# A change to a kernel

A Trainium2 kernel in raw Bass. Each change is traced through the code before it is run; then its result is given, and at the end why.

## The inputs

From the reference program:

~~~python
D_MODEL = 1024
BATCH = 1
SEQ = 256
DEPTH = 1
GRID_W = 64
CTX_LEN = 256
RET_HEADS = 8
RET_QK_DIM = 128
RET_V_DIM = 256
RET_QK = RET_HEADS * RET_QK_DIM
RET_V = RET_HEADS * RET_V_DIM
RET_CHUNK = 128
ROPE_BASE = 10000.0
CONV_DIM = D_MODEL
CONV_WIDTH = 31
N_BRANCHES = 2
N_GROUPS = 4
EXPERTS_PER_GROUP = 8
N_EXPERTS = N_GROUPS * EXPERTS_PER_GROUP
EXPERT_TOP_K = 2
EXPERT_FF = 512
LN_EPS = 1e-5
ALPHA = (2.0 * DEPTH) ** 0.25
BETA = (8.0 * DEPTH) ** -0.25
Q_OFF = 0
K_OFF = Q_OFF + RET_QK
V_OFF = K_OFF + RET_QK
G_OFF = V_OFF + RET_V
GLU_OFF = G_OFF + RET_V
GATE_OFF = GLU_OFF + 2 * CONV_DIM
IN_COLS = GATE_OFF + N_BRANCHES * D_MODEL
EPS = 1e-6
CHUNK = 128
GM_GROUPS = 8
GM_GROUP_DIM = 64
GM_WIDTH = GM_GROUPS * GM_GROUP_DIM
WINDOW = 128
Q_HEADS = 8
KV_HEADS = 2
Q_PER_KV = Q_HEADS // KV_HEADS
HEAD_DIM = 64
ATTN_WIDTH = Q_HEADS * HEAD_DIM
KV_WIDTH = KV_HEADS * HEAD_DIM
REL_BUCKETS = 32
REL_MAX_EXACT = REL_BUCKETS // 2
REL_MAX_DIST = 128
TOP_K = 2
def setup_inputs(seed=0):
    out = dict(first_inputs(seed))
    for name, value in second_inputs(seed + 1).items():
        if name != "x":
            out[name + "_2"] = value
    return out
def setup_inputs(seed=0):
    import zlib
    import numpy as np
    out = dict(_drawn_inputs(seed))
    spreads = {}
    factors = {'b_ada': 6.688,
     'b_in': 5.553,
     'conv_dw_b': 8.0,
     'conv_ln_g': 26.888,
     'conv_ln_b': 50.034,
     'b_conv_out': 39.945,
     'b_mix_out': 13.141,
     'b_router_grp': 23.813,
     'b_router_exp': 27.188,
     'ln2_b': 2.965,
     'attn_norm_g_2': 3.647,
     'gm_v_norm_g_2': 31.41,
     'gm_b_spatial_2': 20.75,
     'attn_sinks_2': 34.176,
     'router_group_b_2': 26.672,
     'router_expert_b_2': 31.264,
     'ln1_b': 3.247,
     'ffn_norm_g_2': 8.0,
     'router_group_w_2': 3.119,
     'router_expert_w_2': 3.538,
     'expert_w_gate_2': 2.738}
    for name, (base, spread) in spreads.items():
        noise = np.random.default_rng([zlib.crc32(name.encode()), seed]).standard_normal(out[name].shape)
        drawn = base * np.exp(spread * noise) if base else spread * noise
        out[name] = __import__('jax').numpy.asarray(drawn.astype(out[name].dtype))
    for name, factor in factors.items():
        out[name] = (out[name] * factor).astype(out[name].dtype)
    return out
~~~

## The kernel

This version passes the check below. Parts that the changes do not touch are left out, as marked.

~~~python
from contextlib import ExitStack
import numpy as np
import concourse.bass as bass
from concourse import mybir
F32 = mybir.dt.float32
ALU = mybir.AluOpType
ACT = mybir.ActivationFunctionType
AX = mybir.AxisListType
P = 128
D = 1024
L = 256
DT = D // P
LT = L // P
HEADS, DV = 8, 256
TAPS = 31
HALO = TAPS // 2
# ... lines 17 to 41 left out
    for kind in kinds:
# ... lines 43 to 67 left out
CCOLS, NC = columns(("ident", 128), ("ones", 128), ("pick", 9), ("cos", 256), ("sin", 256), ("dpos", 512),
# ... lines 69 to 76 left out
def make_jobs():
    jobs, loads, dense = [], [], 0
# ... lines 79 to 90 left out
    def experts(n):
        for e in range(EXPERTS[n] - 1):
            for q in range(3):
                jobs.append(dict(src=f"moe{n}", b=3 * e + q, kind="moe", half=0, w=len(loads), i=len(jobs)))
# ... lines 95 to 101 stand in the diff
    for n, (phase, parts) in enumerate(order):
        for src, count, kinds in parts:
            first = sum(x["src"] == src for x in loads)
# ... lines 105 to 111 stand in the diff
                    loads.append(dict(src=src, b=b, bay=3 if (src, b) == ("ret", 3) else bay_of(phase)))
        experts(n)
    last_of = {j["w"]: j["i"] for j in jobs}
    pieces = [w for w, x in enumerate(loads) if x["src"] == "piece"]
    last_of |= {w: last_of[pieces[-1]] for w in pieces}
    for w, x in enumerate(loads):
        before = [v for v in range(w) if loads[v]["bay"] == x["bay"]]
# ... lines 119 to 122 left out
def build(nc, a):
    jobs, J, loads, last_of = make_jobs()
    first_of_moe = [J[f"moe{n}", 0, 0] for n in range(2)]
    with ExitStack() as ctx:
# ... lines 127 to 136 left out
        uT = sb("uT", [P, DT, L])
        RA = sb("RA", [P, 2 * DT, L])
        KQ = sb("KQ", [P, 2 * DT, L])
        kT, qT = KQ[:, 0:DT, :], KQ[:, DT:2 * DT, :]
        Kc = sb("Kc", [P, DT, L])
        Vc = sb("Vc", [P, 2 * DT, L])
        V = sb("V", [P, 2 * DT, L])
        biasr = sb("biasr", [P, 2, 512])
        ZC = sb("ZC", [P, DT * (L + 2 * HALO) + DT * L])
        zpad = ZC[:, 0:DT * (L + 2 * HALO)].rearrange("p (a n) -> p a n", a=DT)
        conv = ZC[:, DT * (L + 2 * HALO):].rearrange("p (a n) -> p a n", a=DT)
        extra = sb("extra", [P, 7 * 512])
        small = sb("small", [P, 7, 1024])
        raw, Eqd, Eqb, Ddec, kw, Pc, Ph = (small[:, i, :].rearrange("p (a n) -> p a n", a=4) for i in range(7))
# ... lines 151 to 163 left out
        rs = sb("rs", [P, L])
        rt = biasr[:, :, :].rearrange("p a n -> p (a n)")
        def flat(t):
            return t[:, :, :].rearrange("p a n -> p (a n)")
# ... lines 168 to 180 left out
        dead = const[:, CCOLS["cos"]:CCOLS["cos"] + 2560]
# ... lines 182 to 187 left out
        ys, S = mw[:, 0:512], mw[:, 512:768]
# ... lines 189 to 218 left out
        ctxT, ucT = RA[:, 0:DT], RA[:, DT:2 * DT]
# ... lines 220 to 230 left out
        raw2 = rawf.rearrange("p (a n) -> p a n", a=LT)
        PP = [ctx.enter_context(nc.psum_tensor(f"PP{i}", [P, 4, L], F32)) for i in range(2)]
        MB = [ctx.enter_context(nc.psum_tensor(f"MB{i}", [P, 2, L], F32)) for i in range(4)]
        held = J["mix", 0, 0]["pair"]
        assert held == J["out2", 0, 0]["pair"]
        bank = [flat(PP[(held + i // 2) % 2])[:, 512 * (i % 2):512 * (i % 2 + 1)] for i in range(4)]
# ... lines 237 to 248 left out
        PPt = [p[:, :, :].rearrange("p a n -> p (a n)").rearrange("p (a n) -> p a n", a=LT) for p in PP]
# ... lines 250 to 257 left out
        ORDER, _ = columns(("key", 13), ("rank", 13), ("ids", 13), ("offs", 16), ("base", 16), ("cap", 16))
# ... lines 259 to 275 left out
        dve_own, act_own = sem("dve_own"), sem("act_own")
# ... lines 277 to 280 left out
        sums_made, seventh, seven_kept = sem("sums_made"), sem("seventh"), sem("seven_kept")
        bias_full = [sem("bias_full0"), sem("bias_full1")]
        dec_arg, dec_ready, eq_ready, sc_ps, p_sb, pc_sb, o_ps, o_kept = (sem(n) for n in (
            "dec_arg", "dec_ready", "eq_ready", "sc_ps", "p_sb", "pc_sb", "o_ps", "o_kept"))
        var_ready, std_ready, g_silu, ret_ready, ret_turned, ret_kept = (sem(n) for n in (
            "var_ready", "std_ready", "g_silu", "ret_ready", "ret_turned", "ret_kept"))
        mix_in = sem("mix_in")
        LN = {k: sem(f"ln_{k}") for k in ("in", "mean", "centred", "squared", "squares", "summed", "rooted", "divided", "out_a", "out_v")}
# ... lines 289 to 307 left out
        def out_wait(eng):
            ln_wait(eng, "out_a", 1)
            ln_wait(eng, "out_v", 1)
        def ln_say(eng, ins, step, value):
            ins.then_inc(LN[step], 1)
            ln_wait(eng, step, value)
        def w_wait(eng, w):
            eng.wait_ge(w_full[loads[w]["bay"]], (32 if loads[w]["bay"] >= 7 else 16) * (loads[w]["nth"] + 1))
        def tail_bays(n):
            return TAILS[f"moe{n}"]
        piece = [w for w, x in enumerate(loads) if x["src"] == "piece"]
# ... lines 319 to 336 stand in the diff
        bias_step = flat(sT)[:, 0:L]
        ret_halves = [[[retT[:, 8 * j + 4 * k:8 * j + 4 * k + 4, P * t:P * (t + 1)] for k in range(2)] for t in range(LT)] for j in range(2)]
        ret_homes = ([four(extra[:, 2048 + 512 * i:2560 + 512 * i]) for i in range(3)] + [four(dead[:, 2048:2560])] +
                     [four(flat(KQ)[:, 2048 + 512 * i:2560 + 512 * i]) for i in range(4)])
        ret_sums = [ret_homes[4 * j:4 * j + 4] for j in range(2)]
        ORDER_OF_SUMS = ([("u", q) for q in range(5)] + [("w", i, q) for i in range(G7) for q in range(5)] + [("s", q) for q in range(4)] +
                         [("w", i, q, 0) for i in range(G7, S7 + 2) for q in range(4)] +
# ... lines 344 to 350 stand in the diff
            src, b = SEVEN[i]
            return J[src, 2 * b + 1 if src == "ret" else b, 0]
        def seven_wait(eng, i, p):
            if p == 6:
                eng.wait_ge(job_done, seven_job(i)["i"] + 1)
# ... lines 356 to 373 stand in the diff
            eng.wait_ge(job_done, j["i"] + 1)
        class Own:
# ... lines 376 to 390 left out
        def _(sp):
            expert = [None]
            def load(w):
                x = loads[w]
                if x["prev"] is not None:
                    sp.wait_ge(job_done, last_of[x["prev"]] + 1)
                s = a["w_" + x["src"]]
                bay = bays[x["bay"]]
                block = s[x["b"]]
                if x["src"] == "moe1" and x["b"] >= 3 * FIXED:
                    step = x["b"] // 3
                    if x["b"] % 3 == 0:
                        if step == FIXED:
                            sp.wait_ge(moe[1]["items_ready"], 2)
                        expert[0] = sp.value_load(tab[0:1, 40 + step:41 + step], min_val=0, max_val=EXPERTS[1] - 1)
                    block = s[bass.ds(3 * expert[0] + x["b"] % 3, 1)].rearrange("a p n -> p (a n)")
                if x["bay"] >= 7:
                    sp.dma_start(bay[0], block[:, 0:bay[2]]).then_inc(w_full[x["bay"]], 16)
                    sp.dma_start(bay[1], block[:, bay[2]:BLK]).then_inc(w_full[x["bay"]], 16)
                    return
                sp.dma_start(bay[:, 0:s.shape[2]], block).then_inc(w_full[x["bay"]], 16)
            PARTS = (("wg_full", None, "gate_done"), ("wu_full", "wu_rest", "up_done"), ("wd_full", "wd_rest", "down_done"))
            def last_experts(n):
# ... lines 414 to 418 left out
                sp.wait_ge(job_done, max(last_of[w] for w in range(end) if loads[w]["bay"] in own) + 1)
# ... lines 420 to 449 left out
            load(9)
            job_wait(sp, J["glu", 2, 0])
            sp.dma_start(ctxT, a["ctxT"]).then_inc(ld_c, 16)
            for w in range(10, at[0]):
# ... lines 454 to 462 stand in the diff
                    job_wait(sp, J["ret", 3, 0])
                elif loads[w]["bay"] == 5:
                    sp.wait_ge(ret_turned, 6)
                elif loads[w]["bay"] == 6:
                    job_wait(sp, J["cout", 1, 0])
# ... lines 468 to 478 left out
            for w in range(at[2], at[3]):
                bay = loads[w]["bay"] if w <= at[2] + SPARE else None
                if bay == 7:
                    job_wait(sp, J["gates2", 3, 0])
                elif bay == 3:
                    sp.wait_ge(b2["b_ps"], 2)
                elif bay == 6:
                    job_wait(sp, J["pa", 0, 1])
                elif bay == 5:
                    job_wait(sp, J["out2", 1, 0])
# ... lines 489 to 498 left out
        def _(pool):
# ... lines 500 to 506 left out
            job_wait(pool, J["glu", 0, 0])
# ... lines 508 to 510 left out
            for n in range(14):
                if n >= 2:
                    pool.wait_ge(seven_kept, 7 * (n + 1))
                pool.dma_start(biasr[:, n % 2, :], a["bias_rows"][:, n * 512:(n + 1) * 512].partition_broadcast(P)
                               ).then_inc(bias_full[n % 2], 16)
            job_wait(pool, J["moe0", SPARE_USES[-1], 0])
# ... lines 517 to 525 left out
            job_wait(pool, J["gates2", 3, 0])
# ... lines 527 to 532 left out
        def _(act):
# ... lines 534 to 549 left out
            for b in range(4):
                j = J["glu", b, 0]
                job_wait(act, j)
                act.wait_ge(ld_vec, 16)
                if b >= 2:
                    kept = J["glu", b - 2, 0]
                    act.wait_ge(pair_free[kept["pair"]], kept["use"] + 1)
# ... lines 557 to 563 left out
            def raw_copy(r, src, b, bias):
                j = J[src, b, 0]
                job_wait(act, j)
                if r:
                    act.wait_ge(rope_done, r)
                else:
                    last = J["glu", 3, 0]
                    act.wait_ge(pair_free[last["pair"]], last["use"] + 1)
# ... lines 572 to 581 left out
            for b in range(2):
                act.wait_ge(seven_kept, 7 * (b + 1))
# ... lines 584 to 625 left out
            for b in range(4):
# ... lines 627 to 630 left out
                act.wait_ge(seven_kept, 7 * (G7 + b + 1))
                nc.scalar.activation(gate_raw[b % 2], gate_raw[b % 2], ACT.Silu).then_inc(g_silu, 1)
# ... lines 633 to 635 left out
            for b in range(4):
                act.wait_ge(seven_kept, 7 * (S7 + b + 1))
                gate = gates_t[:, :, 512 * b:512 * (b + 1)]
                nc.scalar.activation(gate, gate, ACT.Sigmoid).then_inc(g_silu, 1)
            for half in range(2):
                ln_wait(act, "centred", half + 1)
                h = slice(4 * half, 4 * half + 4)
                nc.scalar.activation(SQ1[:, h, :], conv[:, h, :], ACT.Square).then_inc(LN["squared"], 1)
            nc.scalar.activation(warm, cst("eps", 1), ACT.Sqrt)
            ln_wait(act, "summed", 1)
            nc.scalar.activation(rs[:, :], MB[1][:, 0, :], ACT.Sqrt, bias=cst("eps", 2)[:, 0:1]).then_inc(LN["rooted"], 1)
# ... lines 647 to 656 left out
            def route_and_experts(n):
# ... lines 658 to 724 left out
                job_wait(act, J[f"moe{n}", 0, 0])
# ... lines 726 to 736 left out
                for k in range(E - 1):
                    if k:
                        job_wait(act, J[f"moe{n}", 3 * k, 0])
# ... lines 740 to 762 left out
                    for nth, (w, kind, _) in enumerate(steps[k + 1] if k + 2 < E else [(WINDOWS[n], "M", 0)]):
                        place = 32 + k + 1 if nth else k + 1
                        at = act.value_load(tab[0:1, place:place + 1], min_val=0, max_val=512)
                        if nth == 0:
# ... lines 767 to 770 left out
                            job_wait(act, J[f"moe{n}", 3 * k + 1, 0])
# ... lines 772 to 811 left out
            nc.scalar.activation(rs[:, :], MB[3][:, 0, :], ACT.Sqrt, bias=cst("eps", 2)[:, 1:2]).then_inc(n2["rooted"], 1)
            def copy_job(src, out, func, b=0, **kw):
                j = J[src, b, 0]
                job_wait(act, j)
# ... lines 816 to 821 left out
            nc.scalar.activation(rs[:, 0:2], rs[:, 0:2], ACT.Sqrt).then_inc(b2["vstd"], 1)
            j = J["kv2", 0, 0]
            job_wait(act, j)
# ... lines 825 to 842 left out
            nc.scalar.activation(Kct[:, 1, 512:1024], acc[1][1], ACT.Copy, scale=r_("rd")[:, 1:2]).then_inc(fin["scaled"], 1)
            act.wait_ge(fin["scaled"], 2)
# ... lines 845 to 851 stand in the diff
                W, out, kind = W_of(j), PP[j["pair"]], j["kind"]
                if kind == "ada":
                    for k in range(DT):
                        at, late = 32 * (k % 4), j["b"] - 4
                        ins = pe.matmul(out[at:at + 32, 0:2, :].rearrange("p a n -> p (a n)"), sT[:, k, 8 - late:40 - late],
                                        W[:, k * 512:(k + 1) * 512], start=k < 4 and late == 0, stop=k >= 4 and late == 7,
                                        tile_position=(0, at))
                elif kind in ("cm8", "cm8c", "cm4"):
                    K = {"cm4": 4}.get(kind, 8)
                    X = {"cm8": {"mix": m_first, "out2": mT, "u2": yT}.get(j["src"], uT), "cm8c": ucT,
                         "cm4": {"pa": conv[:, 4:8], "pb": Eqd}.get(j["src"])}[kind]
                    width = 4096 // K
                    order = (0, 2, 1, 3) if between is not None else range(4)
                    for nth, c in enumerate(order):
                        at = c * P + (512 * j["half"] if K == 4 else 0)
                        for k in range(K):
                            ins = pe.matmul(out[:, c, :], W[:, k * width + at:k * width + at + P], X[:, k, :],
                                            start=k == 0, stop=k == K - 1)
                            if between is not None and nth == 3 and k == 4:
                                between(4)
                        if between is not None:
# ... lines 873 to 882 stand in the diff
                                            stop=k == DT - 1)
                elif kind == "kv":
                    for k in range(DT):
                        pe.matmul(out[:, 0, :], W[:, k * 256:k * 256 + P], uT[:, k, :], start=k == 0, stop=k == DT - 1)
                    for t in range(LT):
                        for k in range(DT):
                            ins = pe.matmul(out[:, 2, t * P:(t + 1) * P], uT[:, k, t * P:(t + 1) * P],
                                            W[:, k * 256 + P:(k + 1) * 256], start=k == 0, stop=k == DT - 1)
                if between is None:
                    ins.then_inc(job_done, 1)
# ... lines 893 to 895 left out
            def deep_job(j, X, ahead_of):
                W, out = W_of(j), PP[j["pair"]]
                if j["use"]:
                    pe.wait_ge(pair_free[j["pair"]], j["use"])
# ... lines 900 to 906 left out
            def first_ada(b):
                j = J["ada", b, 0]
                w_wait(pe, j["w"])
# ... lines 910 to 920 left out
            def glu_piece(q, b, part=(0, 1)):
                if b == 0:
                    w_wait(pe, piece[q])
# ... lines 924 to 963 left out
            pe.matmul(flat(MB[0])[0:QH, 0:384], rel, hot, start=True, stop=True).then_inc(b2["relb_ps"], 1)
# ... lines 965 to 967 left out
            def seven_products(i):
                B11, _, _, B22 = quarters(i)
                made = len(u_sums) + 5 * i
                for p, (x, q, y, sums) in enumerate(((u_sums[0], None, B11, 1), (u_sums[1], None, B22, 2), (lat1, 0, None, made + 1),
# ... lines 972 to 974 left out
                    if p == 0:
                        w_wait(pe, seven_job(i)["w"])
                    pe.wait_ge(sums_made, sums)
                    if n >= 4:
                        pe.wait_ge(seven_kept, n - 3)
                    if y is None:
                        y = sum_at(i, q)
                    for t in range(LT):
                        for k in range(4):
                            if SEVEN[i][0] == "k":
                                ins = pe.matmul(MB[(n + 2) % 4][:, t, :], y[:, k, t * P:(t + 1) * P], x[:, k, :], start=k == 0, stop=k == 3)
                            else:
                                ins = pe.matmul(MB[(n + 2) % 4][:, t, :], x[:, k, t * P:(t + 1) * P], y[:, k, :], start=k == 0, stop=k == 3)
# ... lines 988 to 1011 stand in the diff
                            y = sum_at(i, WEIGHTS_OF[p], j)
                        for k in range(4):
                            ins = pe.matmul(gate_bank(7 * (i - G7) + p), x[:, k, :], y[:, k, :], start=j == 0 and k == 0,
                                            stop=j == parts[-1] and k == 3)
                        if p == 6:
# ... lines 1017 to 1022 stand in the diff
                    pe.wait_ge(pc_sb, h)
                else:
                    pe.wait_ge(rope_done, 4)
                    pe.wait_ge(seven_kept, 40)
# ... lines 1027 to 1030 left out
            def mix_head(h):
# ... lines 1032 to 1035 left out
                else:
                    pe.wait_ge(seven_kept, 42)
# ... lines 1038 to 1068 left out
                    pe.matmul(spare[:, 0:P], ident, ones, start=True, stop=True)
            def mean_of_sums(ready, out, done):
# ... lines 1071 to 1080 stand in the diff
                for k in range(4 * half, 4 * half + 4):
# ... lines 1082 to 1090 stand in the diff
                first = J[src, 0, 0]
                def half_ready(v):
                    if v == 1:
                        w_wait(pe, first["w"])
                    pe.wait_ge(*((ret_kept, 4 + v) if n == 0 else (b2["m_ready"], v)))
                ahead = {0: lambda: half_ready(1), 4: lambda: half_ready(2)}
                if n == 0:
                    ahead[3] = lambda: turn_mixed(1)
                deep_job(first, m_first if n == 0 else mT, ahead)
                if n == 0:
                    pe.wait_ge(m["wr_ready"], 1)
                    pe.matmul(MB[0][:, 0, 0:72], ones, wsum, start=True, stop=True).then_inc(sums_ps, 1)
                j, raw_at = J[src, 1, 0], PP[J[src, 0, 0]["pair"]]
# ... lines 1104 to 1114 left out
                def between(nth):
# ... lines 1116 to 1145 left out
            def route_and_experts(n):
# ... lines 1147 to 1261 left out
                for k in range(E - 1):
# ... lines 1263 to 1265 left out
                    w_wait(pe, jg["w"])
# ... lines 1267 to 1280 left out
                    w_wait(pe, ju["w"])
# ... lines 1282 to 1313 left out
                    w_wait(pe, jd["w"])
# ... lines 1315 to 1382 left out
            w_wait(pe, J["u2", 0, 0]["w"])
# ... lines 1384 to 1395 left out
            def attn_scores(qb):
                if qb:
                    pe.wait_ge(b2["b_ready"], 1)
                else:
                    j = J["kv2", 0, 0]
                    pe.wait_ge(pair_free[j["pair"]], j["use"] + 1)
# ... lines 1402 to 1444 left out
        def _(dve):
# ... lines 1446 to 1448 left out
            def evac(j, ins):
                say(dve, ins, pair_free[j["pair"]], j["use"] + 1)
            dve.wait_ge(ld_c, 16)
            def modulation(b):
                dve.wait_ge(ada_turned, b + 1)
                halves = lambda x: x.rearrange("p (s t) -> p s t", s=2)
# ... lines 1455 to 1484 left out
            for b in range(4):
                job_wait(dve, J["ada", b, 0])
# ... lines 1487 to 1508 left out
            def convolve(first, last):
                for step in range(first, min(last, DT * TAPS)):
# ... lines 1511 to 1514 left out
                    else:
                        ins = V_.scalar_tensor_tensor(conv[:, t, :], zpad[:, t, k:k + L], tap, conv[:, t, :], ALU.mult, ALU.add)
                    if step < DT * TAPS - 1:
# ... lines 1518 to 1524 stand in the diff
                j = J["glu", b, 0]
                dve.wait_ge(sig_ready, b + 1)
# ... lines 1527 to 1543 left out
            def with_bias(j, n, dst):
                job_wait(dve, j)
                dve.wait_ge(bias_full[n % 2], 16 * (n // 2 + 1))
                evac(j, V_.tensor_tensor(dst, PPt[j["pair"]], biasr[:, n % 2, :].unsqueeze(1).to_broadcast([P, LT, 512]), ALU.add))
# ... lines 1548 to 1551 left out
            for out, x, y, op in zip(u_sums, (ctx1, lat1, lat1, ctx1, lat2), (ctx2, lat2, ctx2, lat1, ctx2),
                                     (ALU.add, ALU.add, ALU.add, ALU.subtract, ALU.subtract)):
                V_.tensor_tensor(out, x, y, op).then_inc(sums_made, 1)
            def add_weights(i, q):
                if q == 0:
                    w_wait(dve, seven_job(i)["w"])
                if i == 1 and q >= 3:
                    dve.wait_ge(seventh, q)
                B11, B12, B21, B22 = quarters(i)
                x, y, op = ((B12, B22, ALU.subtract), (B21, B11, ALU.subtract), (B11, B22, ALU.add), (B11, B12, ALU.add),
                            (B21, B22, ALU.add))[q]
                V_.tensor_tensor(sum_at(i, q), x, y, op).then_inc(sums_made, 1)
# ... lines 1564 to 1575 left out
            def add_product(i, p):
# ... lines 1577 to 1588 left out
                if p < 2:
                    if src == "v":
                        dve.wait_ge(bias_full[b % 2], 16 * (b // 2 + 1))
# ... lines 1592 to 1598 left out
            def taps(n):
                tap_at[0] += n
                convolve(tap_at[0] - n, tap_at[0])
            taps(22)
            for i in range(G7):
                for p in range(7):
                    add_product(i, p)
                    if p > 1 and i + 1 < G7:
                        add_weights(i + 1, p - 2)
# ... lines 1608 to 1614 stand in the diff
            def stats(h):
                dve.wait_ge(o_kept, h + 1)
# ... lines 1617 to 1619 left out
                for t in range(LT):
                    ins = V_.bn_aggr(mv[:, t, h, :], bst[:, t, 0:6])
# ... lines 1622 to 1627 stand in the diff
                q = 2 * (h % 2)
                if h >= 2:
# ... lines 1630 to 1632 left out
                V_.scalar_tensor_tensor(Pc[:, q:q + 2, :], MB[0][:, :, :], KSCALE, Eqd[:, q:q + 2, :], ALU.mult, ALU.mult
                                        ).then_inc(pc_sb, 1)
# ... lines 1635 to 1641 stand in the diff
                    context_decay(h + 2)
                if 1 <= h <= 4:
                    x, y, op = TOK[h - 1]
                    dve.wait_ge(sums_made, MADE["s", h - 1] - 1)
# ... lines 1646 to 1661 stand in the diff
            say(dve, V_.tensor_scalar(rstd[:, :].rearrange("p (t h) -> p t h", t=LT), mv[:, :, :, 1], LN_EPS, None, ALU.add),
                var_ready, 1)
# ... lines 1664 to 1667 left out
            def gate_ret(b):
                dve.wait_ge(g_silu, b + 1)
                o = On[:, :, b * 512:(b + 1) * 512]
                say(dve, V_.tensor_tensor(o, o, gate_raw[b % 2], ALU.mult), ret_ready, b + 1)
# ... lines 1672 to 1680 stand in the diff
                    V_.tensor_tensor(bias_step, bias[1], bias[0], ALU.subtract)
                seven_wait(dve, i, p)
                if p == 0:
                    ins = V_.tensor_copy(o11, M) if src == "ret" else V_.tensor_tensor(o11, M, bias[0], ALU.add)
                elif p == 2:
                    link(V_.tensor_copy(o22, M) if src == "ret" else V_.tensor_tensor(o22, M, bias_step, ALU.add))
                    ins = V_.tensor_tensor(o12, o21, o22, ALU.add)
                elif p == 3:
                    link(V_.tensor_tensor(o21, o21, M, ALU.add))
                    ins = V_.tensor_tensor(o22, o22, o21, ALU.add)
                else:
                    into, x = {1: (o21, o11), 4: (o11, o11), 5: (o12, o12), 6: (o21, o21)}[p]
                    ins = V_.tensor_tensor(into, x, M, ALU.add)
                say(dve, ins, seven_kept, 7 * i + p + 1)
            def ret_token_sum(j, q):
# ... lines 1696 to 1698 left out
                if q in (1, 3):
                    dve.wait_ge(sums_made, MADE["r", j, q // 3])
                x, y, op = ((a21, a22, ALU.add), (ret_sums[j][0], a11, ALU.subtract), (a11, a21, ALU.subtract), (a12, ret_sums[j][1], ALU.subtract))[q]
                V_.tensor_tensor(ret_sums[j][q], x, y, op).then_inc(sums_made, 1)
            for b in range(4):
                for p in range(7):
                    add_token_product(G7 + b, p)
                    if p == 1 and b:
                        gate_ret(b - 1)
# ... lines 1708 to 1714 stand in the diff
                    add_token_product(S7 + b, p)
                    if b < 3 and 2 <= p < 6:
                        weight_sum(S7 + b + 1, p - 2)
# ... lines 1718 to 1729 left out
            def centre():
                ln_wait(dve, "mean", 1)
# ... lines 1732 to 1735 left out
            def add_squares():
                ln_wait(dve, "squared", 2)
                V_.tensor_reduce(rs[:, :], SQ1[:, :, :].rearrange("p k n -> p n k"), AX.X, ALU.add).then_inc(LN["squares"], 1)
# ... lines 1739 to 1750 left out
            for p in range(7):
                add_token_product(R7, p)
                if p == 0:
# ... lines 1754 to 1779 stand in the diff
                say(dve, V_.tensor_tensor(m, m, raw2, ALU.add), mix_in, b + 1)
            def fold_router(n):
# ... lines 1782 to 1804 left out
            def keep_tile(n, src, t):
# ... lines 1806 to 1808 left out
                else:
                    job_wait(dve, j)
# ... lines 1811 to 1816 left out
                if t % 4 == 3:
                    dve.wait_ge(m["tile_in"], 8 * n + t + 1)
                    dve.sem_inc(pair_free[j["pair"]], 1)
# ... lines 1820 to 1839 left out
            def route(n):
# ... lines 1841 to 1843 left out
                mean = t2("mean", 2)
# ... lines 1845 to 1864 left out
                if n == 0:
                    V_.scalar_tensor_tensor(r_("nm"), mean[:, :, 0], -1.0, r_("rd"), ALU.mult, ALU.mult).then_inc(m["rs_ready"], 1)
# ... lines 1867 to 2028 left out
                def linked(ins, k, step):
                    ins.then_inc(m["step"], 1)
                    stepped[0] += 1
                    dve.wait_ge(m["step"], k * 3 + step if k is not None else stepped[0])
# ... lines 2033 to 2037 left out
                job_wait(dve, J[f"moe{n}", 1, 0])
# ... lines 2039 to 2094 left out
                for k in range(E - 1):
                    if k:
                        job_wait(dve, J[f"moe{n}", 3 * k + 1, 0])
# ... lines 2098 to 2105 left out
                    job_wait(dve, J[f"moe{n}", 3 * k + 2, 0])
# ... lines 2107 to 2143 left out
                if n == 0:
                    link(V_.reciprocal(r_("rd"), r_("rd")))
                    V_.scalar_tensor_tensor(r_("nm"), mean[:, :, 0], -1.0, r_("rd"), ALU.mult, ALU.mult).then_inc(n2["centre"], 1)
                    for g in range(2):
                        V_.tensor_scalar(Kct[:, 1, g * 512:(g + 1) * 512], acc[1][g], mean[:, 1, 0:1], r_("rd")[:, 1:2],
                                         ALU.subtract, ALU.mult).then_inc(n2["rows_v"], 1)
# ... lines 2150 to 2184 left out
            ins = V_.tensor_tensor(gu, PP[j["pair"]][:, :, :], rs4, ALU.mult)
            ins.then_inc(n2["u2_scaled"], 1)
            dve.wait_ge(n2["u2_scaled"], 1)
            dve.sem_inc(pair_free[j["pair"]], 1)
# ... lines 2189 to 2241 left out
                        evac(j, V_.tensor_tensor(mT[:, 4 * half:4 * half + 4, :], PP[j["pair"]][:, :, :],
                                                 gT[:, 4 * half:4 * half + 4, :], ALU.mult))
# ... lines 2244 to 2251 left out
                evac(j, V_.tensor_tensor(raw[:, :, :], PP[j["pair"]][:, :, :], gT[:, 8 + 4 * half:12 + 4 * half, :], ALU.mult))
# ... lines 2253 to 2260 left out
def tiles(x):
# ... lines 2262 to 2303 left out
def layout(i):
# ... lines 2305 to 2308 left out
    q, k, v, g, za, zb, gates = (slice(cut[n], cut[n + 1]) for n in range(7))
# ... lines 2310 to 2319 left out
    taps = i["conv_dw"][0].reshape(TAPS, DT, P).transpose(2, 1, 0).reshape(P, -1)
# ... lines 2321 to 2367 left out
~~~

## The check

Each version is built for the chip and then run in the instruction-level simulator with its race detector on. The run must end, and the outputs must be finite and agree with the reference within bounds. A version can fail by a data race, a semaphore race, a deadlock, NaN or inf, wrong values, a read of memory that it has not written, or a refusal by the build. The simulator fills memory that was never written with NaN and refuses most reads of bytes that still belong to an earlier tile.

## Change 1, to the kernel above

~~~diff
--- before.py
+++ after.py
@@ -95,7 +95,7 @@
                 loads.append(dict(src=f"moe{n}", b=3 * e + q, bay=bay_of(f"moe{n}")))
     order = (("mix1", (("ada", 4, ["ada"]), ("piece", PIECES, []), ("glu", 4, ["cm8"]), ("q", 2, ["cm8"]),
                        ("k", 2, ["seven"]), ("v", 4, ["seven"]), ("ada", 8, ["ada"]), ("g", 4, ["seven"]), ("gates", 4, ["seven"]),
-                       ("ret", 4, ["ret"]), ("cout", 2, ["tm8"]), ("mix", 2, ["cm8"]))),
+                       ("ret", 4, ["ret"]), ("cout", 2, ["seven"]), ("mix", 2, ["cm8"]))),
              ("mix2", (("u2", 1, ["cm8"]), ("v2", 1, ["tm8"]), ("q2", 1, ["cm8"]), ("kv2", 1, ["kv"]),
                        ("gates2", 4, ["cm8"]), ("pa", 1, ["cm4", "cm4"]), ("pb", 1, ["cm4", "cm4"]),
                        ("out2", 2, ["cm8"]))))
@@ -105,7 +105,7 @@
             for b in range(first, first + count):
                 for half, kind in enumerate(kinds):
                     jobs.append(dict(src=src, b=b, kind=kind, half=half, w=len(loads), i=len(jobs), pair=dense % 2, use=dense // 2))
-                    dense += (src != "ada" or b == 11) and (src, b) != ("glu", 2) and src not in ("k", "v", "g", "gates", "ret")
+                    dense += (src != "ada" or b == 11) and (src, b) != ("glu", 2) and src not in ("k", "v", "g", "gates", "ret", "cout")
                     if src == "glu" and b < 3:
                         jobs[-1]["w"] -= 1
                 if src != "glu" or b == 3:
@@ -319,18 +319,22 @@
         def glu_at(b, c):
             return MB[2 + c // 2][:, c % 2, :] if b == 2 else PP[J["glu", b, 0]["pair"]][:, c, :]
         SEVEN = ([("k", b) for b in range(2)] + [("v", b) for b in range(4)] + [("g", b) for b in range(4)] +
-                 [("gates", b) for b in range(4)] + [("ret", b) for b in range(2)])
-        G7, S7, R7 = 6, 10, 14
+                 [("gates", b) for b in range(4)] + [("ret", b) for b in range(2)] + [("cout", b) for b in range(2)])
+        G7, S7, R7, C7 = 6, 10, 14, 16
         gate_raw = [small[:, i, :].rearrange("p (a n) -> p a n", a=LT) for i in range(2)]
         halves = [[uT[:, 4 * k:4 * k + 4, P * t:P * (t + 1)] for k in range(2)] for t in range(LT)]
         four = lambda x: x.rearrange("p (a n) -> p a n", a=4)
         tok_sums = [four(extra[:, 512 * q:512 * (q + 1)]) for q in range(4)]
         of_half = lambda t, half: four(flat(t)[:, half * 2048:half * 2048 + 1024])
         of_rest = lambda t, half: four(flat(t)[:, half * 2048 + 1024:(half + 1) * 2048])
-        g_sums = [[kw, of_half(V, 0), of_half(V, 1), Kc[:, 0:4, :]], [of_rest(V, 0), of_rest(V, 1), KQ[:, 0:4, :], KQ[:, 4:8, :]]]
+        g_sums = [[kw, Kc[:, 0:4, :], Kc[:, 4:8, :], of_half(V, 0)], [of_rest(V, 0), of_rest(V, 1), KQ[:, 0:4, :], KQ[:, 4:8, :]]]
         s_sums = [[Eqb, Ddec, Pc, Ph], [kw, Kc[:, 0:4, :], Kc[:, 4:8, :], Eqd]]
         r_sums = [[[Eqb, Ddec], [Pc, Ph], [raw, four(dead[:, 0:1024])], [four(dead[:, 1024:2048]), four(extra[:, 0:1024])]],
                   [[kw, Eqd], [four(extra[:, 1024:2048]), uT[:, 0:4, :]], [uT[:, 4:8, :], raw], [Pc, Ph]]]
+        c_sums = [[four(dead[:, 0:1024]), four(dead[:, 1024:2048]), four(extra[:, 0:1024]), Eqb],
+                  [kw, Eqd, four(extra[:, 1024:2048]), Ddec]]
+        conv_halves = [[conv[:, 4 * k:4 * k + 4, P * t:P * (t + 1)] for k in range(2)] for t in range(LT)]
+        conv_sums = [four(flat(uT)[:, 512 * q:512 * (q + 1)]) for q in range(4)]
         gates_t = flat(V).rearrange("p (a n) -> p a n", a=LT)
         m_rows = flat(kT).rearrange("p (a n) -> p a n", a=LT)
         m_first, SQ1 = Kc, Kc
@@ -344,7 +348,8 @@
                          [("r", 0, 0), ("r", 1, 0)] + [("w", S7 + 2, q, 0) for q in range(4)] +
                          [("r", 0, 1), ("r", 1, 1), ("r", 0, 2)] + [("w", S7 + 3, q, 0) for q in range(4)] +
                          [("w", R7, 0, 0), ("w", R7, 1, 0), ("r", 1, 2), ("r", 0, 3), ("r", 1, 3), ("w", R7, 0, 1), ("w", R7, 1, 1)] +
-                         [("w", R7, q, j) for q in (2, 3) for j in range(2)] + [("w", R7 + 1, q, j) for q in range(4) for j in range(2)])
+                         [("w", R7, q, j) for q in (2, 3) for j in range(2)] + [("w", R7 + 1, q, j) for q in range(4) for j in range(2)] +
+                         [("w", C7, q, 0) for q in range(4)] + [("c", q) for q in range(4)] + [("w", C7 + 1, q, 0) for q in range(4)])
         MADE = {x: n + 1 for n, x in enumerate(ORDER_OF_SUMS)}
         WEIGHTS_OF, TOKENS_OF = (None, 1, 0, 2, None, None, 3), (None, 1, 0, 2, None, 3, None)
         def seven_job(i):
@@ -356,18 +361,20 @@
             else:
                 eng.wait_ge(seventh, 6 * i + p + 1)
         def block_of(i, j=0):
-            return J["ret", 2 * SEVEN[i][1] + j, 0] if i >= R7 else seven_job(i)
+            return J["ret", 2 * SEVEN[i][1] + j, 0] if R7 <= i < C7 else seven_job(i)
         def quarters(i, j=0):
             W = bays[loads[block_of(i, j)["w"]]["bay"]].rearrange("p (k n) -> p k n", n=512)
             return W[:, 0:4, 0:256], W[:, 0:4, 256:512], W[:, 4:8, 0:256], W[:, 4:8, 256:512]
         def sum_at(i, q, j=0):
+            if i >= C7:
+                return c_sums[i - C7][q]
             if i >= R7:
                 return r_sums[i - R7][q][j]
             if i >= G7:
                 return (s_sums if i >= S7 else g_sums)[i % 2][q]
             return w_sums[q] if i >= 2 else k_sums[(5 * i + q) % 8]
         def gate_bank(n):
-            x = 1 - J["cout", 0, 0]["pair"]
+            x = J["mix", 0, 0]["pair"]
             return PP[x if n % 4 < 2 else 1 - x][:, 2 * (n % 2), :]
         lat1, lat2, ctx1, ctx2 = uT[:, 0:4, :], uT[:, 4:8, :], ucT[:, 0:4, :], ucT[:, 4:8, :]
         def job_wait(eng, j):
@@ -454,9 +461,11 @@
                 if w == 12:
                     sp.dma_start(wr[0][:, :, :], a["wr0"]).then_inc(ld_wr, 16)
                     sp.dma_start(wr[1][:, :, :], a["wr1"]).then_inc(ld_wr, 16)
-                if (loads[w]["src"], loads[w]["b"]) == ("ret", 3):
+                if (loads[w]["src"], loads[w]["b"]) == ("ret", 2):
                     sp.wait_ge(ret_turned, 4)
-                load(w)
+                    load(w + 1)
+                if (loads[w]["src"], loads[w]["b"]) != ("ret", 3):
+                    load(w)
             for n in FIRST_MOE0:
                 w = at[0] + n
                 if loads[w]["bay"] == 4:
@@ -845,7 +854,7 @@
             act.dma_start(a["out"][1, :, 512:1024], Kct[:, 1, 512:1024]).then_inc(out_done, 16)
         @block.tensor
         def _(pe):
-            def job(j, tiles=None, between=None, at_half=None):
+            def job(j, tiles=None, between=None):
                 w_wait(pe, j["w"])
                 if j["use"]:
                     pe.wait_ge(pair_free[j["pair"]], j["use"])
@@ -873,10 +882,8 @@
                             ins.then_inc(tiles if nth < 3 else job_done, 1)
                             between(nth)
                 elif kind in ("tm8", "tm8c"):
-                    X = conv if j["src"] == "cout" else uT
+                    X = ucT if kind == "tm8c" else uT
                     for t in range(LT):
-                        if t and at_half is not None:
-                            at_half()
                         for k in range(DT):
                             ins = pe.matmul(out[:, 2 * t:2 * t + 2, :].rearrange("p a n -> p (a n)"),
                                             X[:, k, t * P:(t + 1) * P], W[:, k * 512:(k + 1) * 512], start=k == 0,
@@ -988,24 +995,24 @@
                     ins.then_inc(job_done if p == 6 else seventh, 1)
             for i in range(G7):
                 seven_products(i)
-            def token_products(i):
-                parts = range(2) if i >= R7 else range(1)
+            def token_products(i, behind={}):
+                parts = range(2) if R7 <= i < C7 else range(1)
                 for p in range(7):
                     n = 7 * i + p
                     if i == G7 and p in (0, 2):
-                        j = J["cout", 1 - p // 2, 0]
+                        j = J["mix", p // 2, 0]
                         pe.wait_ge(pair_free[j["pair"]], j["use"])
                     elif n >= 7 * G7 + 4:
                         pe.wait_ge(seven_kept, n - 3)
                     for j in parts:
                         if p == 0:
                             w_wait(pe, block_of(i, j)["w"])
-                        (a11, a12), (a21, a22) = ret_halves[j] if i >= R7 else halves
+                        (a11, a12), (a21, a22) = conv_halves if i >= C7 else ret_halves[j] if i >= R7 else halves
                         B11, B12, B21, B22 = quarters(i, j)
-                        made = ret_sums[j] if i >= R7 else tok_sums
+                        made = conv_sums if i >= C7 else ret_sums[j] if i >= R7 else tok_sums
                         x, y = {0: (a11, B11), 4: (a12, B21), 5: (None, B22), 6: (a22, None)}.get(p, (None, None))
                         if x is None:
-                            pe.wait_ge(sums_made, MADE[("r", j, TOKENS_OF[p]) if i >= R7 else ("s", TOKENS_OF[p])])
+                            pe.wait_ge(sums_made, MADE[("c", TOKENS_OF[p]) if i >= C7 else ("r", j, TOKENS_OF[p]) if i >= R7 else ("s", TOKENS_OF[p])])
                             x = made[TOKENS_OF[p]]
                         if y is None:
                             pe.wait_ge(sums_made, MADE["w", i, WEIGHTS_OF[p], j])
@@ -1017,6 +1024,8 @@
                             ins.then_inc(job_done, 1)
                     if p < 6:
                         ins.then_inc(seventh, 1)
+                    if p in behind:
+                        behind[p]()
             def scores(h):
                 if h:
                     pe.wait_ge(p_sb, h)
@@ -1071,10 +1080,8 @@
                 ln_wait(pe, ready, 1)
                 pe.matmul(out[:, 0, :], ones, rs[:, :], start=True, stop=True).then_inc(LN[done], 1)
             pe.wait_ge(ret_kept, 4)
-            mean_of_sums("in", MB[0], "mean")
-            token_products(R7)
-            mean_of_sums("squares", MB[1], "summed")
-            token_products(R7 + 1)
+            token_products(R7, {4: lambda: mean_of_sums("in", MB[0], "mean")})
+            token_products(R7 + 1, {2: lambda: mean_of_sums("squares", MB[1], "summed")})
             out_wait(pe)
             def turn_mixed(half):
                 pe.wait_ge(mix_in, half + 1)
@@ -1082,9 +1089,8 @@
                     for t in range(LT):
                         ins = pe.transpose(MB[k // 2][:, k % 2, t * P:(t + 1) * P], m_rows[:, t, k * P:(k + 1) * P], ident)
                 ins.then_inc(ret_turned, 1)
-            pe.wait_ge(seven_kept, 7 * len(SEVEN))
-            job(J["cout", 0, 0])
-            job(J["cout", 1, 0], at_half=lambda: turn_mixed(0))
+            token_products(C7)
+            token_products(C7 + 1, {3: lambda: turn_mixed(0)})
             def last_projection(n, src):
                 m, E = moe[n], EXPERTS[n]
                 cols = GROUPS + E
@@ -1518,7 +1524,8 @@
                         own.follow(ins)
                     else:
                         link(ins)
-                        ln_say(dve, V_.tensor_reduce(rs[:, :], conv.rearrange("p k n -> p n k"), AX.X, ALU.add), "in", 1)
+            def add_taps():
+                ln_say(dve, V_.tensor_reduce(rs[:, :], conv.rearrange("p k n -> p n k"), AX.X, ALU.add), "in", 1)
             dve.wait_ge(zeroed, 4)
             tap_at = [0]
             for b in range(4):
@@ -1608,7 +1615,7 @@
                     if (i, p) in ((0, 3), (1, 3), (2, 3)):
                         rope(i + 1)
                     else:
-                        taps(12 if (i, p) == (1, 1) else (2, 2, 2, 2, 2, 4)[i] if (i, p) != (5, 6) else 0)
+                        taps(19 if (i, p) == (1, 1) else 4 if (i, p) in ((0, 0), (0, 1)) else (2, 2, 2, 2, 2, 4)[i] if (i, p) != (5, 6) else 0)
                 if i in (2, 3):
                     for h in range(2):
                         (decay, context_decay)[i - 2](h)
@@ -1622,6 +1629,14 @@
                 link(ins)
             (a11, a12), (a21, a22) = halves
             TOK = ((a21, a22, ALU.add), (tok_sums[0], a11, ALU.subtract), (a11, a21, ALU.subtract), (a12, tok_sums[1], ALU.subtract))
+            def weight_sum(i, q, j=0):
+                if q == 0:
+                    w_wait(dve, block_of(i, j)["w"])
+                B11, B12, B21, B22 = quarters(i, j)
+                x, y = ((B12, B11), (B22, sum_at(i, 0, j)), (B22, B12), (B21, sum_at(i, 1, j)))[q]
+                if q in (1, 3):
+                    dve.wait_ge(sums_made, MADE["w", i, q // 2, j])
+                V_.tensor_tensor(sum_at(i, q, j), x, y, ALU.subtract).then_inc(sums_made, 1)
             for h in range(HEADS):
                 dve.wait_ge(dec_ready, h + 1)
                 dve.wait_ge(sc_ps, h + 1)
@@ -1635,7 +1650,11 @@
                 if h + 2 < HEADS:
                     dve.wait_ge(p_sb, h + 1)
                     decay(h + 2)
-                taps(5 if h < 7 else 0)
+                if h < 7:
+                    taps(5)
+                else:
+                    for q in range(3):
+                        weight_sum(G7, q)
                 if h:
                     stats(h - 1)
                 if h + 2 < HEADS:
@@ -1646,16 +1665,7 @@
                     V_.tensor_tensor(tok_sums[h - 1], x, y, op).then_inc(sums_made, 1)
             job_wait(dve, J["ada", 11, 0])
             say(dve, V_.tensor_copy(adaR[:, 0, :], PPt[J["ada", 11, 0]["pair"]][:, 0, :]), ada_kept, 5)
-            def weight_sum(i, q, j=0):
-                if q == 0:
-                    w_wait(dve, block_of(i, j)["w"])
-                B11, B12, B21, B22 = quarters(i, j)
-                x, y = ((B12, B11), (B22, sum_at(i, 0, j)), (B22, B12), (B21, sum_at(i, 1, j)))[q]
-                if q in (1, 3):
-                    dve.wait_ge(sums_made, MADE["w", i, q // 2, j])
-                V_.tensor_tensor(sum_at(i, q, j), x, y, ALU.subtract).then_inc(sums_made, 1)
-            for q in range(4):
-                weight_sum(G7, q)
+            weight_sum(G7, 3)
             late_modulation()
             taps(10)
             stats(HEADS - 1)
@@ -1672,9 +1682,10 @@
             def add_token_product(i, p):
                 src, b = SEVEN[i]
                 M = gate_bank(7 * (i - G7) + p)
-                out = {"g": gate_raw[b % 2], "gates": gates_t[:, :, 512 * b:512 * (b + 1)], "ret": m_rows[:, :, 512 * (b % 2):512 * (b % 2 + 1)]}[src]
+                out = {"g": gate_raw[b % 2], "gates": gates_t[:, :, 512 * b:512 * (b + 1)], "ret": m_rows[:, :, 512 * (b % 2):512 * (b % 2 + 1)],
+                       "cout": raw2}[src]
                 (o11, o12), (o21, o22) = ([out[:, t, 256 * half:256 * (half + 1)] for half in range(2)] for t in range(LT))
-                row_n = 4 + i - G7
+                row_n = 12 + b if src == "cout" else 4 + i - G7
                 bias = [biasr[:, row_n % 2, 256 * half:256 * (half + 1)] for half in range(2)]
                 if p == 0 and src != "ret":
                     dve.wait_ge(bias_full[row_n % 2], 16 * (row_n // 2 + 1))
@@ -1708,7 +1719,7 @@
                     elif 2 <= p < 6:
                         weight_sum(G7 + b + 1, p - 2)
                     else:
-                        taps(3 if b == 0 and p < 2 else 2 if p == 0 else 4)
+                        taps(2 if b == 0 and p < 2 else 1 if p == 0 else 2)
             gate_ret(3)
             for b in range(4):
                 for p in range(7):
@@ -1754,26 +1765,44 @@
                     weight_sum(R7, 2, 1)
                     weight_sum(R7, 3, 0)
                     weight_sum(R7, 3, 1)
+                elif p in (1, 3, 4):
+                    for j in range(2):
+                        weight_sum(R7 + 1, {1: 0, 3: 1, 4: 2}[p], j)
+                elif p == 2:
+                    add_taps()
+                elif p == 5:
                     centre()
-                elif p < 5:
-                    weight_sum(R7 + 1, p - 1, 0)
-                    if p == 2:
-                        add_squares()
-                    weight_sum(R7 + 1, p - 1, 1)
+                else:
+                    for j in range(2):
+                        weight_sum(R7 + 1, 3, j)
             gate_mixed(0)
             for p in range(7):
                 add_token_product(R7 + 1, p)
-                if p == 1:
+                if p == 0:
+                    add_squares()
+                elif p == 2:
                     divide()
+                elif p == 3:
+                    for q in range(4):
+                        weight_sum(C7, q)
             gate_mixed(1)
+            def conv_token_sum(q):
+                (a11, a12), (a21, a22) = conv_halves
+                if q in (1, 3):
+                    dve.wait_ge(sums_made, MADE["c", q // 3])
+                x, y, op = ((a21, a22, ALU.add), (conv_sums[0], a11, ALU.subtract), (a11, a21, ALU.subtract), (a12, conv_sums[1], ALU.subtract))[q]
+                V_.tensor_tensor(conv_sums[q], x, y, op).then_inc(sums_made, 1)
+            out_wait(dve)
+            for q in range(4):
+                conv_token_sum(q)
             for t in range(DT):
                 ins = V_.tensor_scalar(hT[:, t, :], hT[:, t, :], ALPHA, fold[:, 4, t:t + 1], ALU.mult, ALU.add)
             link(ins)
             for b in range(2):
-                j = J["cout", b, 0]
-                job_wait(dve, j)
-                dve.wait_ge(bias_full[b], 16 * 7)
-                evac(j, V_.tensor_tensor(raw2, PPt[j["pair"]], biasr[:, b, :].unsqueeze(1).to_broadcast([P, LT, 512]), ALU.add))
+                for p in range(7):
+                    add_token_product(C7 + b, p)
+                    if b == 0 and 2 <= p < 6:
+                        weight_sum(C7 + 1, p - 2)
                 dve.wait_ge(g_silu, 8)
                 link(V_.tensor_tensor(raw2, raw2, gates_t[:, :, 1024 + 512 * b:1024 + 512 * (b + 1)], ALU.mult))
                 m = m_rows[:, :, 512 * b:512 * (b + 1)]
~~~

### Trace

1. The hunks in order.
 - Job table: `cout` becomes kind `"seven"`.
 - `dense` no longer counts `cout`, so `use` of later jobs falls by one.
 - `SEVEN` gains i = 16, 17 (`C7`). New `c_sums` (dead, extra, Eqb, kw, Eqd, Ddec), `conv_halves`, `conv_sums` in uT. `g_sums[0]` is reordered.
 - `ORDER_OF_SUMS` gains w C7, c, w C7+1.
 - `block_of`, `sum_at` and `gate_bank` are extended; the latter now starts from mix 0's pair.
 - SP loads ret 3 before ret 2, behind `ret_turned` 4.
 - PE `job` loses `at_half`. `token_products` gains `behind`. The means move inside R7 and R7+1. `seven_kept` 7*len(SEVEN) and both `cout` jobs go.
 - DVE: `add_taps` is split from the last tap; tap counts change; `weight_sum` moves up with G7 q 0..2 into h = 7; `cout` is accumulated in `raw2`; the centre, square and divide steps move; `conv_token_sum` is added.

2. Parity. Two `cout` jobs leave `dense`, so the pairs of mix and out2 do not change and `held == J["out2", 0, 0]["pair"]` survives. Write x for mix 0's pair. The last dense job before it is ada 11, in pair 1-x. G7 p = 0 waits for mix 0's pair and `gate_bank(0)` is PP[x]; p = 2 waits for mix 1's pair and `gate_bank(2)` is PP[1-x]. Each wait names the pair it writes.

3. Do the sum numbers match DVE's issue order? The s sums come at h = 1..4, then w G7 q 0, 1, 2 at h = 7 and q 3 after the loop. R7's loop makes w R7+1 q 0, 1, 2, 3 (both j) at p = 1, 3, 4, 6. R7+1 p = 3 makes w C7 q 0..3, then c 0..3, then w C7+1 in C7's p = 2..5. This is the new list exactly.

4. At h = 7, kw and Kc are overwritten. DVE has waited `sc_ps` 8 and read MB[0] for the last `Pc`. The lines in `scores` and `mix_head` that name Kc or kw are left out, so no fault can be based on them. V's half is written only after `job_wait(dve, J["ada", 11, 0])`, as V's sums were before.

5. Are all 248 taps still made? Changes before the gate loop: (1,1) +7, (0,0) and (0,1) +4. In the g loop the old sum is 3+3+4+3*(2+4) = 28, the new one 2+2+2+3*(1+2) = 15. Net change: -2. Printed old calls are 22 + 98 + 35 + 10 + 28 = 193, so 55 come from omitted lines, and `min(last, DT * TAPS)` tolerates overshoot. Whether the old total exceeded 248 by 2 is left out; no finding rests on it.

6. Layer norm order. `add_taps` follows product R7 p = 2; PE's `ln_wait` for "in" follows its p = 4; product 4 needs only product 0 kept. Centre at p = 5 follows the mean. `add_squares` is after R7+1 p = 0, PE's mean after its p = 2, divide after DVE's p = 2. None of these forms a cycle. MB[0] and MB[1] are outside the product banks.

7. Sum buffers. w C7 is written at R7+1 p = 3, after `seven_wait` for an R7+1 product. The Trainium skill's TensorE page says matmuls complete in program order, so every R7 product has finished reading Eqb, dead and extra 0:1024. C7+1's kw, Eqd, extra 1024:2048 and Ddec are written during C7, after all R7+1 products. `conv_sums` in uT comes after DVE's R7+1 p = 6 add. `raw2` is likewise past its last product read if it is the raw slot. All closed.

8. Bias rows. `row_n` = 12 + b gives slot b and a wait for 16*7, as the old `cout` had. Pool loads rows 12 and 13 after `seven_kept` 91 and 98, when rows 10 and 11 have been consumed. Closed.

9. `turn_mixed(0)` after C7+1 p = 3 waits for `mix_in` 1. DVE says it after C7's p = 6 and before any C7+1 add; PE has already issued C7's products and C7+1 p = 0..3. No cycle. SP's ret 3 / ret 2 order waits for `ret_turned` 4, made before R7 begins; the two are in different bays by the printed special case for ret 3 and bay 3, the other bay being left out.

10. Who frees the product banks before mix writes them? In the old code every seven product was kept before the first `cout` job (`seven_kept`, 7*len(SEVEN)), and the mix job's `pair_free` wait covered the evacuation of `cout` 0. Both are gone. For C7+1 the bank index is 77 + p. p = 0 gives 1, PP[x]; p = 1, 2 give PP[1-x]; p = 3 gives 0, PP[x]; p = 4 gives 1, PP[x]; p = 5, 6 give PP[1-x]. The last wait, before p = 6, is `seven_kept` >= n - 3, which proves only that p = 2 was kept. The adds of p = 3 and p = 4 may still be reading PP[x].

11. `deep_job(first...)` then targets PP[x]. Its `pe.wait_ge(pair_free[j["pair"]], j["use"])` asks for the value already required at G7 p = 0; no seven or `cout` add increments `pair_free` now, so it passes at once.

12. Does `ahead` close it? Entry 0 waits for the mix 0 weights and `ret_kept` 5. Entry 3 runs `turn_mixed(1)`, which waits for `mix_in` 2 and thus follows all C7+1 adds, but steps 0 to 2 come first. So all rests on `ret_kept` 5, the copy of MB[0..1] into `m_first`. DVE's printed loop over b contains no such copy up to `mix_in` 2. A DVE copy after it would order everything. A ScalarE copy needs only `ret_turned` 5, available after product p = 3, and orders none of the adds of p = 3 and p = 4. The copying lines are left out. The printed structure favours ScalarE: the first half is turned in the middle of `cout` 1, while DVE is still owed the adds of that block, and the projection is split into halves at 0 and 4 to begin before `mix_in` 2.

13. With that copy on ScalarE, the matmuls of steps 0..2 write PP[x] slots 0..3 while DVE may read slots 0 and 2 for products 3 and 4. The PSUM page calls TensorE write against VectorE read in one bank and quadrant a collision, and asks for a semaphore guard by bank. PE's program order does not hold DVE back.

14. Weighing. The sum order, the aliases and the new waits close. The removed full `seven_kept` wait leaves PP[x] unguarded between C7+1's products 3 and 4 and mix 0, unless the omitted copy is on DVE. The tap total is a weaker, unseen risk of wrong values. The forecast is a data race on PSUM.

Verdict before the run: it fails with a data race (chance of passing: 30 in 100).

### Result

The version failed with a data race.

~~~text
PsumBankConflict: PSUM bank conflict (core 0): PE WRITE(PP0) and the earlier DVE READ(PP0) both use PSUM bank 0, partitions 0-31, and nothing orders them: the earlier instruction is DVE instruction #711 and engine PE is only synchronized with DVE instructions through #710.
Prior Instruction I-9742 : DVE TensorTensor wait:S[seventh]>=106 out=[dt.float32@small_set+512:[[7168, 128], [1, 256]]] in=[dt.float32@small_set+512:[[7168, 128], [1, 256]], dt.float32@PP0_set:[[1024, 128], [1, 256]]] op=AluOpType.add  update:S[dve_own]++1
Current Instruction I-4106 :  PE Matmult wait:S[ret_kept]>=5 out=[dt.float32@PP0_set:[[1024, 128], [1, 256]]] in=[dt.float32@Kc_set:[[2048, 128], [1, 256]], dt.float32@ring_set:[[12288, 128], [1, 128]]] start_tensor_calc=True stop_tensor_calc=False tile_size=(128, 128) tile_position=(0, 0) 
~~~

## Trying a fix

Steps 10 to 13 found this. `seventh` >= 106 is 6*17+3+1, so DVE #711 adds product 3 of `C7 + 1`; I-4106, held only by `ret_kept` 5, overwrites its PP0 bank. The repair must wait for products 3 and 4: `seven_kept` 7*17+5 = 124.

~~~diff
--- before.py
+++ after.py
@@ -1092,4 +1092,5 @@
             token_products(C7)
             token_products(C7 + 1, {3: lambda: turn_mixed(0)})
+            pe.wait_ge(seven_kept, 7 * (C7 + 1) + 5)
             def last_projection(n, src):
                 m, E = moe[n], EXPERTS[n]
~~~

Count 124 follows the adds of products 3 and 4, the last readers of mix 0's pair. Products 5 and 6 use the other pair, which mix 1 reaches only after `turn_mixed(1)` and `mix_in` 2. Both awaited adds need only products already issued, so the wait forms no cycle. The remaining risk is a fault hidden until now in the omitted lines, or a tap total short of 248; reaching mix 0 without another report makes both less likely. Chance of passing: 85 in 100.

The patched version passed the check.

The run confirms that a wait at 124 closes the race and that no second fault shows; the patched version was not run on a chip. It cures the fault. Bank 0 of that pair alone needs only 123, so the wait also gives up a safe overlap of mix 0's matmuls into that bank with the add of product 4. That mix 1 comes after `mix_in` 2 rests on the left-out body of `deep_job`. Reaching mix 0 was no evidence about the taps: a short total gives wrong values, which only the comparison of the outputs finds. Two wordings in the try are too narrow. "held only by `ret_kept` 5": `half_ready(1)` also waits for the weights, which orders no add. "need only products already issued": product 0's add, ahead of both, also waits for `bias_full[1]`; no cycle follows.

## Why change 1 failed

The rule is the one that the trace takes from the Trainium skill's PSUM page: a TensorE write and a VectorE read in one bank and quadrant need a semaphore between them. Before the change, `pe.wait_ge(seven_kept, 7 * len(SEVEN))` stood before the first `cout` job, and `evac` then guarded the pair. By that page the fault could also give wrong results on a chip; the failing version was not run on one.

The trace in hindsight. The forecast was right and reached the real cause. Steps 10 and 11 decided it, and both hold. Recounted, bank indices 77 to 83, row waits 91 and 98, and the 193 taps of the old printed calls agree with the code. Step 12 rested on left-out lines: it inferred from structure that the `ret_kept` 5 copy does not follow the adds. The result settles that this count leaves product 3's add unordered, though it does not name the copying engine. Step 13's slots 0..3 for the first steps also rest on the left-out body of `deep_job`; the message shows only slot 0. Step 1 calls `g_sums[0]` reordered, which is not exact: `of_half(V, 1)` is dropped and `Kc[:, 4:8, :]` takes a place in the list. Step 5's doubt about taps was a weaker one; the patched version leaves those lines alone and passes, so it closes.

To carry over. When jobs that carried a buffer-free semaphore are moved to another scheme, find the last reader of each PSUM bank and check that the next writer's waits, with numbers, reach that read and not an earlier one.
